# A change to a kernel

A Trainium2 kernel in Tile. Each change is traced through the code before it is run; then its result is given, and at the end why.

## The reference

~~~python
import numpy as np
def setup_inputs():
    B, S, D = (16, 2048, 1024)
    return {'x': np.random.randn(B, S, D).astype(np.float32), 'w': np.random.randn(D, D).astype(np.float32), 'decay': (0.9 * np.random.rand(D) + 0.05).astype(np.float32)}
def reference(x, w, decay):
    B, S, D = x.shape
    xw = x @ w
    out = np.zeros_like(xw)
    out[:, 0, :] = xw[:, 0, :].copy()
    for t in range(1, S):
        out[:, t, :] = decay[None, :] * out[:, t - 1, :] + xw[:, t, :]
    return out.astype(np.float32)
import numpy as _np_drawn
_drawn = setup_inputs
def setup_inputs():
    _np_drawn.random.seed(47498954)
    return _drawn()
~~~

## The kernel

This version passes the check below.

~~~python
import dataclasses
from contextlib import ExitStack
import concourse.bass as bass
import concourse.tile as tile
from concourse import mybir
from concourse._compat import with_exitstack
from concourse.masks import make_identity
FP32 = mybir.dt.float32
BF16 = mybir.dt.bfloat16
ALU = mybir.AluOpType
def _ap(ap_obj: bass.AP, new_ap, extra_offset=0):
    return dataclasses.replace(
        ap_obj,
        ap=[list(p) for p in new_ap],
        offset=ap_obj.offset + extra_offset,
    )
@with_exitstack
def kernel_body(
    ctx: ExitStack,
    tc: tile.TileContext,
    x: bass.AP,
    w: bass.AP,
    decay: bass.AP,
    out: bass.AP,
):
    nc = tc.nc
    pin = tc.keep_in_program_order
    B, S, D = x.shape
    assert w.shape == (D, D)
    NQ = 4
    P = 32
    CQ = D // NQ
    K = CQ // P
    M = K // 2
    TL = 512
    NJ = TL // P
    NC = S // TL
    R = K // 2
    CH = D // 2
    CR = CH // NQ
    const = ctx.enter_context(tc.tile_pool(name="const", bufs=1))
    sb = ctx.enter_context(tc.tile_pool(name="sb", bufs=1))
    psp = ctx.enter_context(tc.tile_pool(name="psp", bufs=1, space=bass.MemoryType.PSUM))
    turns = {}
    def ring(pool, name, count, shape, dtype=FP32):
        i = turns[name] = turns.get(name, -1) + 1
        return pool.tile(shape, dtype, name=f"{name}{i % count}")
    def quad(q):
        return slice(q * P, (q + 1) * P)
    chunks = [(b, c * TL) for b in range(B) for c in range(NC)]
    nch = len(chunks)
    groups = [[c, c + 1] for c in range(0, nch, 2)]
    for g in groups:
        assert chunks[g[0]][0] == chunks[g[1]][0]
    dec = const.tile([128, K], FP32, name="dec")
    squares = [const.tile([128, K], FP32, name="squares")]
    wsb = const.tile([128, K, K, NQ, P], BF16, name="wsb")
    wcols = wsb.rearrange("p k (h r) q i -> p k h q r i", h=2)
    def ot_tile(nj):
        return ring(sb, "ot", 4, [128, nj, CR])
    xb_of = {}
    xw_of = {}
    xt_of = {}
    def load(c, q, j0=0, j1=NJ):
        b, t0 = chunks[c]
        if c not in xb_of:
            xb_of[c] = ring(sb, "xb", 3, [128, NJ, CQ], BF16)
        pin(nc.gpsimd.dma_start(
            out=xb_of[c][quad(q), j0:j1],
            in_=_ap(x, [[D, P], [P * D, j1 - j0], [1, CQ]],
                    (b * S + t0 + j0 * P) * D + q * CQ)))
    def turn(c, j0=0, j1=NJ, m0=0, m1=M):
        if c not in xw_of:
            xw_of[c] = ring(sb, "xw", 2, [128, M, NJ, P, 2], BF16)
        src = xb_of[c][:, j0:j1].rearrange("p j c -> p (j c)").bitcast(FP32)
        dst = xw_of[c].rearrange("p m j i e -> p (m j i e)").bitcast(FP32)
        pin(nc.vector.transpose(
            out=dst.rearrange("p (m j i) -> p j m i", m=M, i=P)[:, j0:j1, m0:m1],
            in_=src.rearrange("p (j m c) -> p j m c", m=M, c=P)[:, :, m0:m1]))
    def part(c, copy, m0, m1, j0=0, j1=NJ):
        if c not in xt_of:
            xt_of[c] = ring(sb, "xt", 5, [128, M, 2, TL], BF16)
        src = xw_of[c][:, m0:m1, j0:j1].rearrange("p m j i e -> p m e (j i)")
        pin(copy(out=xt_of[c][:, m0:m1, :, j0 * P:j1 * P], in_=src))
    def matmul(ps, n, k, xt, t0=0, t1=TL, start=0, pairs=None):
        if pairs is None:
            rhs = xt[:, k // 2, k % 2, t0:t1]
        else:
            rhs = pairs[:, k // 2, t0 // P:t1 // P, :, k % 2].rearrange("p j i -> p (j i)")
        lhs = wsb[:, k, n].rearrange("p q i -> p (q i)")
        pin(nc.tensor.matmul(
            out=ps[:, t0:t1] if ps.shape[1] >= t1 else ps,
            lhsT=lhs,
            rhs=rhs,
            start=(k == 0 and t0 == start),
            stop=(k == K - 1),
        ))
    last = {}
    class Tile:
        def __init__(self, g, n, ps, outlets):
            self.b, self.t0 = chunks[g[0]]
            self.T = TL * len(g)
            self.n, self.ps, self.outlets = n, ps, outlets
            self.paired = n % R != R - 1
            if len(tiles) in flips or len(tiles) - len(slots) in flips:
                self.paired = not self.paired
            self.turn = len(tiles)
            self.lot = sum(t.paired for t in tiles)
            self.prev = None if self.t0 == 0 else last[n]
            if self.t0 + self.T < S:
                last[n] = const.tile([128, 1], FP32, name=f"keep{n}", bufs=2)
                self.keep = last[n]
            else:
                self.keep = None
        @property
        def so(self):
            if not hasattr(self, "held"):
                self.held = sb.tile([128, 2 * TL + 2], FP32, name=f"so{self.turn % 4}")
            return self.held
        def decayed(self, src):
            h = ring(sb, "h", 4, [128, TL])[:, 0:self.T // 2]
            pin(nc.scalar.activation(
                out=h, in_=src, func=mybir.ActivationFunctionType.Copy,
                scale=dec[:, self.n:self.n + 1]))
            return h
        def pair(self):
            if self.paired:
                self.copy()
                self.odd()
                self.zero()
                self.join()
        def copy(self):
            self.xs = sb.tile([128, 2 * TL], FP32, name=f"xs{self.lot % 3}")[:, 0:self.T]
            pin(nc.scalar.copy(out=self.xs, in_=self.ps))
        def odd(self):
            self.g = self.decayed(self.ps[:, 0:self.T:2])
        def zero(self):
            if self.prev is None:
                pin(nc.gpsimd.memset(self.so[:, 1:2], 0.0))
            else:
                pin(nc.scalar.copy(out=self.so[:, 1:2], in_=self.prev))
        def join(self):
            odds = self.xs[:, 1:self.T:2]
            pin(nc.gpsimd.tensor_tensor(out=odds, in0=self.g, in1=odds, op=ALU.add))
        def scan(self):
            T, n, so = self.T, self.n, self.so
            if self.paired:
                pin(nc.vector.tensor_tensor_scan(
                    out=so[:, 3:T + 2:2],
                    data0=squares[-1][:, n:n + 1].to_broadcast([128, T // 2]),
                    data1=self.xs[:, 1:T:2],
                    initial=0.0 if self.prev is None else self.prev,
                    op0=ALU.mult,
                    op1=ALU.add,
                ))
            else:
                parts = self.ps if isinstance(self.ps, tuple) else (self.ps,)
                size = T // len(parts)
                for i, ps in enumerate(parts):
                    self.run(ps, i * size, size)
        def run(self, ps, t, size):
            n, so = self.n, self.so
            if t:
                before = so[:, t + 1:t + 2]
            else:
                before = 0.0 if self.prev is None else self.prev
            pin(nc.vector.tensor_tensor_scan(
                out=so[:, t + 2:t + 2 + size],
                data0=dec[:, n:n + 1].to_broadcast([128, size]),
                data1=ps,
                initial=before,
                op0=ALU.mult,
                op1=ALU.add,
            ))
        def scan_half(self, half):
            size = self.T // 2
            self.run(self.ps[half], half * size, size)
        def complete(self):
            if self.paired:
                self.even()
                self.fill()
            if self.keep is not None:
                self.save()
        def even(self):
            self.h = self.decayed(self.so[:, 1:self.T + 1:2])
        def fill(self):
            T = self.T
            pin(nc.gpsimd.tensor_tensor(
                out=self.so[:, 2:T + 2:2], in0=self.h, in1=self.xs[:, 0:T:2], op=ALU.add))
        def save(self):
            pin(nc.scalar.copy(out=self.keep, in_=self.so[:, self.T + 1:self.T + 2]))
        def back(self, half=None):
            n, c0 = self.n, self.n % R * P
            for outlet in self.outlets:
                if half not in (None, outlet.half):
                    continue
                t0, nj = outlet.t0, outlet.nj
                pin(nc.vector.transpose(
                    out=outlet.ot[:, :, c0:c0 + P],
                    in_=self.so[:, 2 + t0:2 + t0 + nj * P].rearrange(
                        "p (i t) -> p i t", t=P)))
                outlet.missing.remove(n)
                if not outlet.missing:
                    outlet.store(self.b, self.t0)
    class Outlet:
        def __init__(self, ns, nj, half=0, queues=(nc.sync,), pieces=1):
            self.pieces = pieces
            self.ns, self.missing, self.half = ns, set(ns), half
            self.nj, self.t0, self.queues = nj, half * nj * P, queues
            self.ot = ot_tile(nj)
        def store(self, b, t0):
            n0 = self.ns[0]
            c0 = n0 % R * P
            size = len(self.ns) * P
            nj = self.nj // self.pieces
            for j in range(0, self.nj, nj):
                for i, q in enumerate((0, 2, 1, 3)):
                    pin(self.queues[i % len(self.queues)].dma_start(
                        out=_ap(out, [[D, P], [P * D, nj], [1, size]],
                                (b * S + t0 + self.t0 + j * P) * D
                                + n0 // R * CH + q * CR + c0),
                        in_=self.ot[quad(q), j:j + nj, c0:c0 + size]))
    room = [ot_tile(2 * NJ).rearrange("p j c -> p (j c)") for _ in range(2)]
    size = M * CH
    stage = {(0, 0): room[0][:, 0:size],
             (0, 1): room[0][:, size:size * 3 // 2].bitcast(BF16),
             (1, 0): room[1][:, 0:size // 2].bitcast(BF16),
             (1, 1): room[1][:, size // 2:size].bitcast(BF16)}
    def load_w(queues, h, e):
        for i, q in enumerate((0, 2, 1, 3)):
            pin(queues[i % len(queues)].dma_start(
                out=stage[h, e][quad(q)].rearrange("p (m d) -> p m d", m=M),
                in_=_ap(w, [[2 * D, P], [2 * P * D, M], [1, CH]],
                        (q * CQ + e) * D + h * CH)))
    def settle(h, e, m, copy):
        src = stage[h, e][:, m * CH:(m + 1) * CH]
        pin(copy(out=wcols[:, 2 * m + e, h],
                 in_=src.rearrange("p (q r i) -> p q r i", q=NQ, r=R)))
    idle = const.tile([128, TL], BF16, name="idle")
    spare = ring(psp, "spare", 1, [128, TL])
    rows = const.tile([128, 2, P], FP32, name="rows")
    touch = const.tile([128, 1], BF16, name="touch")
    load_w((nc.sync, nc.scalar), 0, 0)
    pin(nc.vector.memset(idle, 0.0))
    pin(nc.vector.memset(rows, 0.0))
    pin(nc.scalar.copy(out=touch, in_=idle[:, 0:1]))
    gates = [const.tile([128, 128], BF16, name=f"gate{q}") for q in range(NQ)]
    for gate in gates:
        pin(nc.vector.memset(gate, 0.0))
    def spin(count, by):
        for _ in range(count):
            pin(nc.tensor.matmul(out=spare, lhsT=by, rhs=idle, start=True, stop=True))
    spin(22, idle[:, 0:128])
    H = NJ // 2
    halves = ((0, H), (H, NJ))
    for q in range(NQ):
        pin(nc.sync.dma_start(
            out=rows[q * P:q * P + R],
            in_=_ap(decay, [[P, R], [CH, 2], [1, P]], q * CR)))
    cols = const.tile([128, 2, P], FP32, name="cols")
    def load_half(i):
        for q in range(NQ):
            load(i // 2, q, *halves[i % 2])
    def spin_on(q):
        pin(nc.scalar.copy(out=gates[q][quad(q), 0:1], in_=xb_of[0][quad(q), 0, 0:1]))
        spin(3 if q < NQ - 1 else 2, gates[q])
    def load_part(i):
        load_w((nc.gpsimd,), *((0, 1), (1, 0), (1, 1))[i])
    def part_one(i, copy):
        part(i // 8, copy, i % 4, i % 4 + 1, *halves[i // 4 % 2])
    def settle_one(i, copy):
        settle(i // 8, i // 4 % 2, i % 4, copy)
    def decays(i):
        pin(nc.vector.transpose(out=cols, in_=rows))
        pin(nc.vector.tensor_copy(
            out=dec.rearrange("p (h r) -> p h r", h=2), in_=cols[:, :, 0:R]))
        square(0)
    def square(i):
        pin(nc.vector.tensor_tensor(
            out=squares[-1][:, 0:K], in0=dec, in1=dec, op=ALU.mult))
    def square_again(i):
        squares.append(ring(psp, "spare1", 1, [128, TL]))
        pin(nc.scalar.copy(out=squares[1][:, 0:K], in_=squares[0]))
    ident = const.tile([128, 128], FP32, name="ident")
    def identity(i):
        pin(nc.gpsimd.memset(ident, 0.0))
        pin(nc.gpsimd.affine_select(
            out=ident, in_=ident, compare_op=ALU.not_equal, fill=1.0, base=0,
            pattern=[[-1, 128]], channel_multiplier=1))
    def ending(i):
        b, t0 = chunks[-1]
        nb = TL // 128
        pts = [ring(psp, name, count, [128, R, 128])
               for name, count in (("spare1", 1), ("ps", 3), ("ps", 3), ("spare", 1))]
        wides = [ring(sb, *spot, [128, NQ, R, P])
                 for spot in (("xb", 3), ("xb", 3), ("xb", 3), ("h", 4))]
        def cross(blocks, rs):
            for i in blocks:
                for r in rs:
                    t = 2 + i * 128
                    pin(nc.tensor.transpose(
                        out=pts[i][:, r], in_=tiles[r - R].so[:, t:t + 128], identity=ident))
        def leave(i, copy):
            pin(copy(out=wides[i].rearrange("p q r i -> p r q i"),
                     in_=pts[i].rearrange("p r (q i) -> p r q i", q=NQ)))
            pin(nc.sync.dma_start(
                out=_ap(out, [[D, 128], [1, CH]], (b * S + t0 + i * 128) * D + CH),
                in_=wides[i].rearrange("p q r i -> p (q r i)")))
        cross((0,), range(R))
        cross((1,), range(R))
        cross((2, 3), range(R - 1))
        cross((2, 3), (R - 1,))
        for i in range(nb):
            leave(i, (nc.scalar.copy, nc.vector.tensor_copy)[i % 2])
    slots = [(g, n) for g in groups[:-1] for n in range(K)]
    slots += [([c], n) for c in groups[-1] for n in range(K)]
    tiles = []
    def turn_and_load(c):
        turn(c)
        if 2 <= c < nch - 3:
            loads.extend((c + 3, q) for q in range(NQ))
    loads = [(c, q) for c in (2, 3, 4) for q in range(NQ)]
    deeds = {
        "P": lambda s: tiles[s % len(slots)].pair(),
        "S": lambda s: tiles[s % len(slots)].scan(),
        "C": lambda s: tiles[s % len(slots)].complete(),
        "B": lambda s: tiles[s % len(slots)].back(),
        "T": turn_and_load,
        "X": lambda c: part(c, nc.scalar.copy, 0, 2),
        "Y": lambda c: part(c, nc.scalar.copy, 2, M),
        "x": lambda c: part(c, nc.vector.tensor_copy, 0, 2),
        "y": lambda c: part(c, nc.vector.tensor_copy, 2, M),
        "W": lambda i: settle_one(i, nc.vector.tensor_copy),
        "w": lambda i: settle_one(i, nc.scalar.copy),
        "M": load_half,
        "U": load_part,
        "E": lambda i: turn(i // 8, *halves[i // 4 % 2], i % 4, i % 4 + 1),
        "F": lambda i: part_one(i, nc.vector.tensor_copy),
        "G": lambda i: part_one(i, nc.scalar.copy),
        "K": spin_on,
        "D": decays,
        "d": square_again,
        "I": identity,
        "V": ending,
        "p": lambda s: tiles[s % len(slots)].copy(),
        "g": lambda s: tiles[s % len(slots)].odd(),
        "z": lambda s: tiles[s % len(slots)].zero(),
        "j": lambda s: tiles[s % len(slots)].join(),
        "a": lambda s: tiles[s % len(slots)].scan_half(0),
        "b": lambda s: tiles[s % len(slots)].scan_half(1),
        "h": lambda s: tiles[s % len(slots)].even(),
        "c": lambda s: tiles[s % len(slots)].fill(),
        "k": lambda s: tiles[s % len(slots)].save(),
        "L": lambda i: load(*loads.pop(0)) if loads else None,
    }
    agenda = {
        -99: "M0 M1 U0 M2 M3 U1 U2 w0 W1 w2 W3 K0 K1 K2 K3 E0 E1 G0 E2 G1 E3 F2 G3 E4 E5 G4 E6 G5 E7 F6 G7 W4 w5 W6 W7 D E8 E9 G8 E10 G9 E11 F10 G11 E12 L E13 G12 L E14 G13 E15 L F14 G15",
        0: "p0 z0 W8 W9 W10 W11",
        1: "g0",
        2: "L S1 L",
        3: "p2 z2 L g2 j0 S3 w12 w13 L w14 L w15 k1",
        4: "j2 B1 d k3",
        5: "p4 L S0 L g4 S2 L k0 h0 j4 B3 h2",
        6: "k2 c0 T2 c2 p5 g5 B0 L X2 L",
        7: "B2 L L Y2 T3 L z4 z5 j5 p6 S4 z6 L g6 L X3 S5 j6 S7 Y3 L S6 h4 k7 k5 c4 k4 h5 B7",
        8: "",
        9: "k6 h6 c5 B4",
        10: "p8 g8 c6 T4 z8 p9 j8 g9 B5 X4",
        11: "L j9 B6 p10 S8 L z9 z10 g10 S9 h8",
        12: "j10 Y4 S11 L c8 h9 T5 c9",
        13: "p12 L g12 B9 j12 X5 S10 L",
        14: "Y5 B8 L B11 h10 z12 c10 S13",
        15: "p14 L g14 S12 j14 T6 h12 L",
        16: "p15 c12 g15 B10 L X6 j15 B12",
        17: "z14 Y6 S14 L B13 z15 h14 S15 p16 z16 c14",
        18: "g16 T7 L h15 j16 p17 g17 B14 z17 c15 X7",
        19: "S16 j17 p18 B15 L g18 L S17 k16 h16 z18 j18",
        20: "Y7 S19 L c16 k17 h17 T8 k19 L c17",
        21: "p20 g20 L S18 X8 j20 B17 B19",
        22: "L h18 p21 c18 B16 k18 g21 B18 Y8 z20 L j21 S20",
        23: "p22 z21 z22 S21 L h20 g22 T9 c20 h21",
        24: "k21 k20 j22 S23 X9 L c21 Y9 B20 L",
        25: "B23 k23 p24 B21 g24 z24 j24 S22 z25",
        26: "p25 T10 k22 h22 g25 c22 S24 X10 j25",
        27: "B22 p26 S25 g26 z26 Y10 j26",
        28: "S27 h25 h24 c25 S26 c24",
        29: "B27 h26 c26 T11 p28 g28 j28 B24",
        30: "p29 B25 g29 z28 j29 S28 z29 S29",
        31: "h28 p30 c28 B26 g30 h29 B28 j30 z30",
        32: "c29 S31 S30 h30 B29 c30 p32 g32 z32 j32 B30 B31 L L",
        33: "p33 g33 z33 j33 S32 h32 c32 k32 L L",
        -20: "z-20",
        -19: "p-20 g-20",
        -18: "j-20 S-19 S-20 k-19 B-19",
        -17: "h-20 k-20 c-20 S-18 k-18",
        -16: "I S-17 B-20 p-16 g-16 j-16",
        -15: "z-15 k-17 B-18 z-16",
        -14: "p-15 g-15 z-14 j-15 B-17",
        -13: "p-14 S-16 g-14 j-14 S-15 h-16 k-16 c-16",
        -12: "S-13 h-15 k-15 c-15 S-14 k-13",
        -11: "p-12 B-13 h-14 B-15 g-12 c-14 k-14 B-16",
        -10: "j-12 B-14 z-12 S-12 z-10 S-11",
        -9: "p-10 k-12 g-10 h-12 B-11 j-10 k-11",
        -8: "S-9 c-12 S-10 k-9",
        -7: "z-7 B-12 h-10 k-10 B-9 c-10 S-8",
        -6: "p-7 g-7 j-7 B-10 B-8",
        -5: "S-7 S-6 h-7 c-7",
        -4: "z-4 S-5 B-7",
        -3: "p-4 B-6 g-4 B-5 j-4",
        -2: "S-3 S-4",
        -1: "S-2 h-4 c-4 a-1 b-1 V",
    }
    flips = (1, 13, 15, -19, -18, -11, -8, -6, -3, -2)
    later = {}
    begun = {"T": 12, "X": 11, "Y": 11}
    for c in range(5, nch):
        first = c // 2 * K
        ahead = (7, 6, 4) if c % 2 else (11, 10, 8)
        for letter, a in zip("TXY", ahead):
            if c >= begun[letter]:
                later.setdefault(first - a, []).append(f"{letter}{c}")
    def usual(s):
        paired = [t.paired for t in tiles]
        do = [f"P{s}"] if paired[s] else []
        if paired[s - 1]:
            do.append(f"S{s - 1}")
        if not paired[s]:
            do.append(f"S{s}")
        do.append(f"C{s - 1}")
        if paired[s - 2]:
            do.append(f"B{s - 2}")
        if not paired[s - 1]:
            do.append(f"B{s - 1}")
        return do + later.get(s, []) + ["L"] * (2 if len(loads) > NQ else 1)
    def rest(s):
        do = [f"S{s - 1}"] if tiles[s - 1].paired else []
        do.append(f"C{s - 1}")
        if tiles[s - 2].paired:
            do.append(f"B{s - 2}")
        return do + [f"B{s - 1}"] + later.get(s, []) + ["L"] * len(loads)
    def perform(do):
        for deed in do:
            deeds[deed[0]](int(deed[1:] or 0))
    perform(agenda[-99].split())
    spares = [spare] + [ring(psp, "spare1", 1, [128, TL])]
    for step, (g, n) in enumerate(slots):
        T = TL * len(g)
        left = step - len(slots)
        if n % R == 0:
            ns, nj = range(n, n + R), T // P
            outlets = [Outlet(ns, nj)]
        if left == -R:
            outlets = []
        if step == 0:
            heads = [ring(psp, "ps", 3, [128, T]) for _ in range(3)]
            firsts = [ps[:, 0:TL] for ps in heads] + [spares[0]]
            seconds = [ps[:, TL:T] for ps in heads] + [spares[1]]
            for j0, j1 in halves:
                for k in range(0, K, 2):
                    for i in range(R):
                        matmul(firsts[i], i, k, xt_of[0], j0 * P, j1 * P, pairs=xw_of[0])
            for k in range(1, K, 2):
                for i in range(R):
                    matmul(firsts[i], i, k, xt_of[0])
            for k0 in range(0, K, 2):
                for i in range(R):
                    for k in (k0, k0 + 1):
                        matmul(seconds[i], i, k, xt_of[1], 0, H * P,
                               pairs=xw_of[1] if k0 < 4 else None)
            for i in range(R):
                for k in range(K):
                    matmul(seconds[i], i, k, xt_of[1], H * P, TL, H * P,
                           pairs=xw_of[1] if i < 2 else None)
        if step < R:
            ps = heads[n] if n < 3 else tuple(spares)
        else:
            if step == K + 1:
                ps = nexts
            elif len(g) == 2 or n % R < 3:
                ps = ring(psp, "ps", 3, [128, T])
            else:
                ps = ring(psp, "spare", 1, [128, TL])
            todo = [(k, l) for k in range(K) for l in range(len(g))]
            if step < K:
                todo.sort(key=lambda kl: kl[0] % 2)
            elif step == K:
                todo = []
                nexts = ring(psp, "ps", 3, [128, T])
                for l in range(len(g)):
                    for i, both in enumerate((ps, nexts)):
                        for k in range(K):
                            matmul(both[:, l * TL:(l + 1) * TL], n + i, k, xt_of.get(g[l]),
                                   pairs=xw_of[g[l]] if g[l] in (3,) else None)
            elif step == K + 1:
                todo = []
            if left == -1:
                ps = tuple(both[:, t:t + TL // 2] for t, both in zip(
                    (0, TL // 2), (ps, ring(psp, "ps", 3, [128, TL]))))
                for t, half in zip((0, TL // 2), ps):
                    for k in range(K):
                        matmul(half, n, k, xt_of[g[0]], t, t + TL // 2, t)
                todo = []
            for k, l in todo:
                matmul(ps[:, l * TL:(l + 1) * TL], n, k, xt_of[g[l]])
        tiles.append(Tile(g, n, ps, outlets))
        do = agenda.get(step, agenda.get(left) if left >= -20 else None)
        if do is None:
            do = usual(step)
        else:
            do = do.split()
            if left == -20:
                do = rest(step) + do
        perform(do)
    assert not loads
_INS = ['x', 'w', 'decay']
_OUTS = [((16, 2048, 1024), 'float32')]
def kernel(**inputs):
    import numpy as _np
    import concourse.bacc as _bacc
    import concourse.tile as _tile
    from concourse import mybir as _mybir
    from concourse.bass_utils import run_bass_kernel_spmd as _run
    nc = _bacc.Bacc("TRN2", target_bir_lowering=False, num_devices=1)
    arrays, args = {}, []
    for name in _INS:
        a = _np.ascontiguousarray(inputs[name])
        if a.dtype.kind in "iu":
            a = a.astype(_np.int64)
        arrays[f"in_{name}_dram"] = a
        args.append(nc.dram_tensor(f"in_{name}_dram", a.shape, _mybir.dt.from_np(a.dtype), kind="ExternalInput").ap())
    for i, (shape, dtype) in enumerate(_OUTS):
        dt = _mybir.dt.from_np(_np.dtype(dtype))
        args.append(nc.dram_tensor(f"out_{i}_dram", shape, dt, kind="ExternalOutput").ap())
    with _tile.TileContext(nc) as tc:
        kernel_body(tc, *args)
    r = _run(nc, [arrays], core_ids=[0])
    got = tuple(r.results[0][f"out_{i}_dram"] for i in range(len(_OUTS)))
    return got[0]
~~~

## The check

Each version is built for the chip and then run in the instruction-level simulator with its race detector on. The run must end, and the outputs must be finite and agree with the reference within bounds. A version can fail by a data race, a semaphore race, a deadlock, NaN or inf, wrong values, a read of memory that it has not written, or a refusal by the build. The simulator fills memory that was never written with NaN and refuses most reads of bytes that still belong to an earlier tile. Tile gives a tile its slot at its first write; tiles of one tag take their slots in the order in which the code first writes them, while other ready work may be reordered; a deadlock over slots is found when the kernel is built. The race detector takes semaphore waits and drains, with what follows from them, as order. Queue order serves between TensorE's matmuls and transposes, except in the row-tile case below; on another engine it does not order a compute instruction's write after an earlier compute instruction's read, whatever the distance. It also counts as data races, when nothing orders them, two engines on one PSUM bank and 32-partition quadrant, reads included; two matmuls from different row tiles of one tiling mode into one bank and quadrant; and two Pool instructions in which different Q7 cores both read or both write the same 16 partitions, the cores being counted from each operand's start partition. A wait on an engine's compute instruction covers its earlier compute instructions. Most reads of SBUF or PSUM bytes last written under another tensor's name are refused, padding included.

## Change 1, to the kernel above

~~~diff
--- before.py
+++ after.py
@@ -203,23 +203,22 @@
                 if not outlet.missing:
                     outlet.store(self.b, self.t0)
     class Outlet:
-        def __init__(self, ns, nj, half=0, queues=(nc.sync,), pieces=1):
-            self.pieces = pieces
+        def __init__(self, ns, nj, half=0, shared=False):
             self.ns, self.missing, self.half = ns, set(ns), half
-            self.nj, self.t0, self.queues = nj, half * nj * P, queues
+            self.nj, self.t0, self.shared = nj, half * nj * P, shared
             self.ot = ot_tile(nj)
         def store(self, b, t0):
+            self.b, self.at = b, t0 + self.t0
+            self.send(nc.sync, (0, 1) if self.shared else (0, 2, 1, 3))
+        def send(self, queue, quads):
             n0 = self.ns[0]
             c0 = n0 % R * P
             size = len(self.ns) * P
-            nj = self.nj // self.pieces
-            for j in range(0, self.nj, nj):
-                for i, q in enumerate((0, 2, 1, 3)):
-                    pin(self.queues[i % len(self.queues)].dma_start(
-                        out=_ap(out, [[D, P], [P * D, nj], [1, size]],
-                                (b * S + t0 + self.t0 + j * P) * D
-                                + n0 // R * CH + q * CR + c0),
-                        in_=self.ot[quad(q), j:j + nj, c0:c0 + size]))
+            for q in quads:
+                pin(queue.dma_start(
+                    out=_ap(out, [[D, P], [P * D, self.nj], [1, size]],
+                            (self.b * S + self.at) * D + n0 // R * CH + q * CR + c0),
+                    in_=self.ot[quad(q), :, c0:c0 + size]))
     room = [ot_tile(2 * NJ).rearrange("p j c -> p (j c)") for _ in range(2)]
     size = M * CH
     stage = {(0, 0): room[0][:, 0:size],
@@ -342,6 +341,7 @@
         "d": square_again,
         "I": identity,
         "V": ending,
+        "O": lambda s: tiles[s % len(slots)].outlets[0].send(nc.scalar, (2, 3)),
         "p": lambda s: tiles[s % len(slots)].copy(),
         "g": lambda s: tiles[s % len(slots)].odd(),
         "z": lambda s: tiles[s % len(slots)].zero(),
@@ -390,23 +390,23 @@
         32: "c29 S31 S30 h30 B29 c30 p32 g32 z32 j32 B30 B31 L L",
         33: "p33 g33 z33 j33 S32 h32 c32 k32 L L",
         -20: "z-20",
-        -19: "p-20 g-20",
+        -19: "p-20 g-20 O-21",
         -18: "j-20 S-19 S-20 k-19 B-19",
         -17: "h-20 k-20 c-20 S-18 k-18",
         -16: "I S-17 B-20 p-16 g-16 j-16",
         -15: "z-15 k-17 B-18 z-16",
         -14: "p-15 g-15 z-14 j-15 B-17",
-        -13: "p-14 S-16 g-14 j-14 S-15 h-16 k-16 c-16",
+        -13: "p-14 S-16 g-14 O-17 j-14 S-15 h-16 k-16 c-16",
         -12: "S-13 h-15 k-15 c-15 S-14 k-13",
         -11: "p-12 B-13 h-14 B-15 g-12 c-14 k-14 B-16",
         -10: "j-12 B-14 z-12 S-12 z-10 S-11",
-        -9: "p-10 k-12 g-10 h-12 B-11 j-10 k-11",
+        -9: "O-13 p-10 k-12 g-10 h-12 B-11 j-10 k-11",
         -8: "S-9 c-12 S-10 k-9",
         -7: "z-7 B-12 h-10 k-10 B-9 c-10 S-8",
-        -6: "p-7 g-7 j-7 B-10 B-8",
+        -6: "p-7 g-7 j-7 B-10 O-9 B-8",
         -5: "S-7 S-6 h-7 c-7",
         -4: "z-4 S-5 B-7",
-        -3: "p-4 B-6 g-4 B-5 j-4",
+        -3: "p-4 B-6 g-4 B-5 j-4 O-5",
         -2: "S-3 S-4",
         -1: "S-2 h-4 c-4 a-1 b-1 V",
     }
@@ -448,7 +448,7 @@
         left = step - len(slots)
         if n % R == 0:
             ns, nj = range(n, n + R), T // P
-            outlets = [Outlet(ns, nj)]
+            outlets = [Outlet(ns, nj, shared=left >= -6 * R)]
         if left == -R:
             outlets = []
         if step == 0:
~~~

### Trace

1. The hunks, in order.
- `Outlet.__init__`: `queues` and `pieces` go and `shared` comes. `ot_tile(nj)` is still called once per outlet (tags ot0..ot3, one slot each).
- `store`: records `self.b` and `self.at`, then sends quadrants (0, 1) or all four on `nc.sync`.
- `send`: issues one `dma_start` per quadrant from `self.ot` to DRAM `out`.
- `deeds["O"]`: sends quadrants (2, 3) on `nc.scalar`.
- Agenda: O-21, O-17, O-13, O-9 and O-5 are inserted at steps -19, -13, -9, -6 and -3.
- Outlet construction: `shared=left >= -6 * R`.
- No PSUM tile, no explicit semaphore and no pool tag changes.

2. Constants. D=1024, NQ=4, CQ=256, K=8, M=4, TL=512, NJ=16, NC=4, R=4, CH=512, CR=128. There are 64 chunks and 32 groups. The slots number 31·8 + 2·8 = 264. An outlet is built when `n % R == 0`, so every fourth step. `left >= -24` starts at step 240 = 30·8, where n=0.

3. Which outlets are shared? They are the ones built at left = -24 (n=0, T=1024, nj=32), -20 (n=4, nj=32), -16 (chunk 62, n=0, nj=16), -12 (n=4, nj=16) and -8 (chunk 63, n=0, nj=16). At -4 `outlets = []`, and those columns leave through `ending`. Five shared outlets face five O deeds. Tile -21 (step 243) holds the list made at step 240, -17 the one from 244, -13 the one from 248, -9 the one from 252, -5 the one from 256. Each `outlets[0]` therefore names a different shared outlet, and none loses its quadrants 2 and 3 or is sent twice.

4. Does any O run before `store` sets `self.b` and `self.at`, and before the last B has written its columns? `store` runs only when `missing` is empty.
- Outlet -24: step -20 executes `rest(step) + do`. With s=244, that yields S243 if paired, C243, B242 if paired, and B243. The steps before it use `usual`, which emits B(s-2) when that tile is paired and B(s-1) when the latter is not, so B240 and B241 are out by step 243, and an unpaired 242 is out there too. B-21 at step -20 completes the set, and O-21 comes at -19.
- Outlet -20: B-19 at -18, B-20 at -16, B-18 at -15, B-17 at -14. O-17 comes at -13.
- Outlet -16: B-13, B-15 and B-16 at -11, B-14 at -10. O-13 opens step -9.
- Outlet -12: B-11 at -9, B-12 and B-9 at -7, B-10 at -6. In the -6 list, O-9 stands directly after B-10.
- Outlet -8: B-8 at -6, B-7 at -4, B-6 and B-5 at -3. O-5 closes step -3, two deeds after B-5.
No attribute is missing when Python builds the program, and every column is written earlier in trace order.

5. Addresses. The old expression was `(b * S + t0 + self.t0 + j * P) * D + n0 // R * CH + q * CR + c0`, with only j=0 because pieces was 1. The new one is `(self.b * S + self.at) * D + n0 // R * CH + q * CR + c0` with `at = t0 + self.t0`, the same number. `half` is 0, so `self.t0` is 0. For n0=4: `n0 // R * CH` = 512, c0=0, size=128. The source `self.ot[quad(q), :, c0:c0 + size]` is [32, nj, 128], matching [[1024, 32], [32768, nj], [1, 128]]. For nj=32 the last row is 31·32+31 = 1023, inside the 1024-row group; for nj=16 it is 511. Quadrants (0, 1) plus (2, 3) cover all 512 columns of the half once. For unshared outlets the tuple (0, 2, 1, 3) keeps the old order.

6. Legality of the scalar-issued store. It is an FP32 SBUF to FP32 DRAM plain copy. The Trainium skill's DMA page says plain transfers may be issued from SP or ACT, casts only from GpSimd; nothing is cast here. Partitions come from dim 0 with 32 rows. Descriptor load: 32 partitions by 32 rows makes about 1024 runs, spread over 16 engines, far from 65,535 per engine.

7. Is the ACT store ordered after the vector transposes that fill `ot`? The transposes `out=outlet.ot[:, :, c0:c0 + P]` are on the vector engine, and the DMA reads the same named tile, so the dependency is a RAW on a tracked tile. Tile emits the semaphore wait for it, whichever queue issues the DMA. Queue order between sync and scalar is not relied on: the two pairs of stores read disjoint partitions and write disjoint columns.

8. Does a later `ot` write overtake an O read? The tags rotate by four, so outlet -8 takes the name of outlet -24. Its first write is B-8 at step -6, and it must wait for both the sync stores (step -20) and the scalar stores (step -19) of the old tile. Both are traced before the new `ot_tile` call at step -8, and the release of the old tile depends on all of them. Outlets -20, -16 and -12 have no successor, as nothing is built at -4. No O touches an `ot` after its slot passes on. An access under a stale name is therefore absent.

9. Could the ACT queue stall into a cycle? O-9 on ACT waits for B-10 (vector), which needs tile -10's finished `so`. Its scalar work is `z-10` at -10, `p-10 g-10` at -9 and `h-10 k-10` at -7, its Pool work `j-10` at -9 and `c-10` at -7, all traced earlier. O-5 waits for B-5, whose tile is unpaired or has its scalar work earlier: `S-5` at -4 reads PSUM directly. Step -5 holds no copy for it, so no later ACT instruction feeds it. O-17 sits between `g-14` and `j-14`; B-17 was traced at -14 before it. O-13 leads step -9, with B-14 at -10. Every wait points backwards in the pinned order, so the ACT delay costs time and forms no cycle.

10. Neighbours. After O-21 the ACT queue runs `k-19` and the `h-20` group, reading `so` and `dec`, none of it `ot`. After O-5, `h-4` writes a tile of the h tags, `ending` writes `wides` from the xb and h tags, and `ending` stores columns 512..1023 of chunk 63, whereas O-5 stores columns 256..511. No DRAM overlap arises. HWDGE completion is not FIFO, but no instruction reads `out` back. Semaphore assignment is Tile's, and its lines are not printed.

11. Weighing. No fault was found. The riskiest access is the O-9 read of `ot` straight after B-10 on another engine; it is closed by the tracked dependency on `self.ot` and by `store` having run when `missing` emptied. Next is the reuse of the tag by B-8, closed by O-21 being traced eleven steps before the tag's new tile is made. The forecast is that the run ends with the same values as before.

Verdict before the run: it passes the check (chance of passing: 93 in 100).

### Result

The version passed the check. It also gave the right result on a Trainium2 chip.

## Why change 1 passed

A near version deadlocked:

~~~text
DeadlockException: Deadlock detected!
Tile ot2_7826 (needed by I-7921, InstStreamTranspose from kernel.py::198) is waiting for a slot of tag 'ot2' (without tag= or offset=, a tile's tag is its name) of pool 'sb' (bufs=1); all of that tag's slots are held by ot2_7330.
Tile ps2_8001 (needed by I-8002, InstMatmult from kernel.py::91) is waiting for a slot of tag 'ps2' (without tag= or offset=, a tile's tag is its name) of pool 'psp' (bufs=1); all of that tag's slots are held by ps2_7924.
If the tiles on a line above must be live at the same time, raise bufs= for their tag or give some of them another tag.
  line 534, in kernel: with _tile.TileContext(nc) as tc:
~~~

From that version to this one:

~~~diff
--- before.py
+++ after.py
@@ -342,5 +342,5 @@
         "I": identity,
         "V": ending,
-        "O": lambda s: tiles[s].outlets[0].send(nc.scalar, (2, 3)),
+        "O": lambda s: tiles[s % len(slots)].outlets[0].send(nc.scalar, (2, 3)),
         "p": lambda s: tiles[s % len(slots)].copy(),
         "g": lambda s: tiles[s % len(slots)].odd(),
~~~

The place that could most easily have broken is which outlet an `O` deed names. `tiles` is still growing when the agenda runs: at step -19 it holds 246 entries. `tiles[s % len(slots)]` turns -21 into 243, whose outlet was built at step 240. Its columns are written and its sync half is stored by step -20, and its name passes on only at step 256, so the scalar store at step 245 delays no earlier write.

The near version's `tiles[s]` counted from the end of the partial list: 246 - 21 = 225, the outlet of step 224. `room` takes ot0 and ot1, so the outlet of step 4m takes ot((2 + m) % 4): steps 224 and 240 both get ot2, as in the message. The old ot2_7330 then had a read traced at step 245, while ot2_7826 had to be written by an earlier `back`, likely the vector transpose I-7921 of step 240's columns. That write waits for a release which depends on the later store. `pin` keeps the queues in traced order, and the ps2 wait is likely downstream, matmuls waiting for scans stuck behind it.

The deciding rule comes from the message and the tile-pool code: with `bufs=1`, a name's next tile cannot be written before the old tile's last reader.

The trace in hindsight. Step 3 decided it, with step 8: "Tile -21 (step 243) holds the list made at step 240" is the index the modulus gives, and step 8 then follows the four-name rotation to the slot's release. Step 3 did not quote `s % len(slots)` or note that `tiles` is partial, and step 11 ranked the O-9 read above this. One clause is false: step 8 says that nothing is built at -4. The code does construct an `Outlet` at step 260, and its `ot_tile` call takes ot3, the name of outlet -20. `outlets = []` then drops it and nothing writes it, so it takes no slot and the conclusion of step 8 stands. The recount holds: 264 slots, kept shared outlets at 240, 244, 248, 252 and 256, and eleven steps from -19 to -8. Steps 7 and 10 rested on Tile's unprinted semaphore assignment. The pass settles that doubt for the simulator and the separate chip run shows a right result.

To carry over. When a deferred store picks its tile by a negative index into a list still being built, compute the index from the length at that moment, then check that the store is traced before the first write of the tile that next takes the same one-slot name.
